# A change to a kernel

A Trainium2 kernel in raw Bass. Each change is traced through the code before it is run; then its result is given, and at the end why.

## The inputs

From the reference program:

~~~python
D_MODEL = 1024
BATCH = 1
SEQ = 1024
DEPTH = 1
HEAD_DIM = 64
FOX_HEADS = 8
SWA_HEADS = 8
SWA_KV_HEADS = 2
SWA_GROUP = SWA_HEADS // SWA_KV_HEADS
FOX_W = FOX_HEADS * HEAD_DIM
SWA_QW = SWA_HEADS * HEAD_DIM
SWA_KVW = SWA_KV_HEADS * HEAD_DIM
MIX_WIDTH = FOX_W + SWA_QW
WINDOW = 128
Q_BLOCK = 128
ROPE_THETA = 10000.0
OFF_FQ = 0
OFF_FK = OFF_FQ + FOX_W
OFF_FV = OFF_FK + FOX_W
OFF_FF = OFF_FV + FOX_W
OFF_SQ = OFF_FF + FOX_HEADS
OFF_SK = OFF_SQ + SWA_QW
OFF_SV = OFF_SK + SWA_KVW
IN_COLS = OFF_SV + SWA_KVW
PEER_HEADS = 8
N_KEYS = 128
N_EXPERTS = N_KEYS * N_KEYS
PEER_DKEY = 256
PEER_HALF = PEER_DKEY // 2
PEER_TOPK = 16
PEER_TOK_BLOCK = 128
LN_EPS = 1e-5
ALPHA = (2.0 * DEPTH) ** 0.25
BETA = (8.0 * DEPTH) ** -0.25
kernel_name = "hymba_fox_swa_sink_peer_deepnorm"
_drawn_inputs = setup_inputs
def setup_inputs(seed: int = 0) -> dict:
    key = jax.random.key(seed)
    ks = jax.random.split(key, 14)
    f32 = jnp.float32
    nrm = lambda k, shape: jax.random.normal(k, shape, dtype=f32)
    x = nrm(ks[0], (BATCH, SEQ, D_MODEL))
    w_in = nrm(ks[1], (DEPTH, D_MODEL, IN_COLS)) * D_MODEL ** -0.5
    b_forget = 0.1 * nrm(ks[2], (DEPTH, FOX_HEADS))
    swa_sinks = 0.1 * nrm(ks[3], (DEPTH, SWA_HEADS))
    w_out = nrm(ks[4], (DEPTH, MIX_WIDTH, D_MODEL)) * MIX_WIDTH ** -0.5 * BETA
    ln1_g = 1.0 + 0.01 * nrm(ks[5], (DEPTH, D_MODEL))
    ln1_b = 0.01 * nrm(ks[6], (DEPTH, D_MODEL))
    w_query = nrm(ks[7], (DEPTH, D_MODEL, PEER_HEADS * PEER_DKEY)) * D_MODEL ** -0.5
    sub_keys = nrm(ks[8], (DEPTH, PEER_HEADS, 2, N_KEYS, PEER_HALF)) * PEER_HALF ** -0.5
    expert_u = nrm(ks[9], (DEPTH, N_EXPERTS, D_MODEL)) * D_MODEL ** -0.5
    expert_v = nrm(ks[10], (DEPTH, N_EXPERTS, D_MODEL)) * BETA
    ln2_g = 1.0 + 0.01 * nrm(ks[11], (DEPTH, D_MODEL))
    ln2_b = 0.01 * nrm(ks[12], (DEPTH, D_MODEL))
    return {"x": x, "w_in": w_in, "b_forget": b_forget, "swa_sinks": swa_sinks, "w_out": w_out,
            "ln1_g": ln1_g, "ln1_b": ln1_b, "w_query": w_query, "sub_keys": sub_keys,
            "expert_u": expert_u, "expert_v": expert_v, "ln2_g": ln2_g, "ln2_b": ln2_b}
def setup_inputs(seed=0):
    import zlib
    import numpy as np
    out = dict(_drawn_inputs(seed))
    spreads = {}
    factors = {'swa_sinks': 51.754, 'ln2_g': 32.004, 'ln2_b': 32.65}
    for name, (base, spread) in spreads.items():
        noise = np.random.default_rng([zlib.crc32(name.encode()), seed]).standard_normal(out[name].shape)
        drawn = base * np.exp(spread * noise) if base else spread * noise
        out[name] = __import__('jax').numpy.asarray(drawn.astype(out[name].dtype))
    for name, factor in factors.items():
        out[name] = (out[name] * factor).astype(out[name].dtype)
    return out
~~~

## The kernel

This version passes the check below. Parts that the changes do not touch are left out, as marked.

~~~python
from contextlib import ExitStack
from dataclasses import dataclass
import numpy as np
import concourse.bass as bass
from concourse import mybir
P = 128
D_MODEL = 1024
SEQ = 1024
KD = D_MODEL // P
TILES = SEQ // P
HEAD_DIM = 64
FOX_HEADS = 8
SWA_HEADS = 8
PAIRS = FOX_HEADS // 2
N_KEYS = 128
PEER_HEADS = 8
TOPK = 16
# ... lines 18 to 20 left out
GATHERED = 3
# ... lines 22 to 26 left out
PICKS = SHARE * GATHERED
TAKES = 2 * TURNS * PICKS
RING = 6
LN_EPS = 1e-5
ALPHA = 2.0 ** 0.25
SCALE = HEAD_DIM ** -0.5
# ... lines 33 to 41 left out
HALVES = ((0, (DENSE + 1) // 2), ((DENSE + 1) // 2, DENSE // 2))
# ... lines 43 to 63 left out
PROBS = 4
# ... lines 65 to 86 left out
def newton_rstd(dve, moments, std, rstd, tmp, moments_done, n_moments, std_done, n_std, step, n):
# ... lines 88 to 90 left out
    dve.tensor_scalar(tmp, moments[:, 1:2], LN_EPS, -0.5, ALU.add, ALU.mult).then_inc(step, 1)
    dve.wait_ge(step, n + 2)
    dve.scalar_tensor_tensor(tmp, tmp, rstd, rstd, ALU.mult, ALU.mult).then_inc(step, 1)
# ... lines 94 to 96 left out
    dve.tensor_tensor(rstd, rstd, tmp, ALU.mult).then_inc(step, 1)
    dve.wait_ge(step, n + 5)
@dataclass
class LocalAttention:
    q_t: list
    sk_t: object
    sv_rows: object
# ... lines 104 to 106 left out
def attention_phase(nc, x_t, w_fox, w_swa, w_skv, w_forget, b_forget, sinks, w_out, consts, mixed_t, neg_c_rows, wide,
                    early, x1_t, ident, iota, local):
    with ExitStack() as ctx:
        sb = lambda name, shape, dt=F32: ctx.enter_context(nc.sbuf_tensor("att_" + name, shape, dt))
        sem = lambda name: ctx.enter_context(nc.semaphore(name))
        xt = wide.rearrange("p c n -> p (c n)").bitcast(BF16).rearrange("p (h c n) -> p h c n", h=2, c=KD)
        flat = lambda at, size: early[:, at:at + size]
        w_raw = flat(0, 3 * KD * P).rearrange("p (j c n) -> p j c n", j=3, c=KD)
        at = 3 * KD * P
        w_pair = flat(at, 6 * KD * P).bitcast(BF16).rearrange("p (k h j c n) -> p k h j c n", k=2, h=2, j=3, c=KD)
        w_o_raw = [flat(at + D_MODEL * c, D_MODEL) for c in range(6)] + [flat(D_MODEL * c, D_MODEL) for c in (1, 2)]
        at += 6 * KD * P
        w_sq = flat(at, 2 * KD * P).bitcast(BF16).rearrange("p (k h c n) -> p k h c n", k=2, h=2, c=KD)
        at += 2 * KD * P
        probs = flat(at, PROBS * SEQ).rearrange("p (k n) -> p k n", k=PROBS)
        raw = flat(at + PROBS * SEQ, SEQ)
# ... lines 123 to 135 left out
        sk_t, sv_rows = local.sk_t, local.sv_rows
        rope_tmp = sb("rope_tmp", [P, SEQ])
        probs_t = sb("probs_t", [P, 2, SEQ])
        neg_max = sb("neg_max", [P, PROBS, 2])
        row_sum = sb("row_sum", [P, PROBS, 2])
# ... lines 141 to 143 left out
        w_kv_raw = probs[:, 0:2].rearrange("p j (c n) -> p j c n", c=KD)
        w_k = (probs[:, 2].bitcast(BF16).rearrange("p (h c n) -> p h c n", h=2, c=KD))
# ... lines 146 to 150 left out
        zeros = probs_t[0:FOX_HEADS, 0]
        s_psum = [ctx.enter_context(nc.psum_tensor(f"s_psum{k}", [P, 2, 512], F32)) for k in range(2)]
        t_psum = [ctx.enter_context(nc.psum_tensor(f"t_psum{k}", [P, 512], F32)) for k in range(2)]
        o_psum = ctx.enter_context(nc.psum_tensor("a_o_psum", [P, P], F32))
        p_psum = ctx.enter_context(nc.psum_tensor("p_psum", [P, 512], F32))
# ... lines 156 to 170 left out
        exp_done, turned, turn_copied = sem("exp_done"), sem("turned"), sem("turn_copied")
        inv_done, normed, pv_done = sem("inv_done"), sem("normed"), sem("pv_done")
        out_hi, out_copied = sem("out_hi"), sem("out_copied")
# ... lines 174 to 176 left out
        with nc.Block() as block:
            @block.sync
            def _(sp):
# ... lines 180 to 183 left out
                for group, (first, count) in enumerate(X_GROUPS[1:], 1):
                    for c in range(first, first + count):
# ... lines 186 to 189 left out
                sp.dma_start(ident[:, :], consts["ident"]).then_inc(const_in, 16)
# ... lines 191 to 197 left out
                def store(pair):
                    sp.wait_ge(out_copied, TILES * (pair + 1))
# ... lines 200 to 203 left out
                def swap(pair):
                    for half in range(2):
                        part = slice(half * 512, half * 512 + 512)
# ... lines 207 to 240 left out
            def _(pe):
# ... lines 242 to 245 left out
                def project_fox(pair, kp, first, last):
                    for piece in range(first, last):
# ... lines 248 to 264 left out
                def project_swa(pair, kp, first, last):
                    for piece in range(first, last):
# ... lines 267 to 299 left out
                for t in range(TILES):
                    mm = pe.transpose(s_psum[1][0:FOX_HEADS, t // 4, t % 4 * P:t % 4 * P + P], f_rows[:, t], ident)
# ... lines 302 to 305 left out
                for t in range(TILES):
                    mm = pe.transpose(t_psum[0][:, t * FOX_HEADS:(t + 1) * FOX_HEADS], c_row[:, t * P:(t + 1) * P],
                                      ident[0:FOX_HEADS, 0:FOX_HEADS])
                mm.then_inc(first_made, 1)
                def scores(pair, kp, u):
# ... lines 311 to 316 left out
                    for half in range((length + 511) // 512):
                        n = min(512, length - half * 512)
                        for hh in range(2):
                            rows = slice(HEAD_DIM * hh, HEAD_DIM * hh + HEAD_DIM)
# ... lines 321 to 326 left out
                def turn(pair, u):
                    qb, n = query_block(pair, u), UNITS * pair + u
                    pe.wait_ge(normed, n + 1)
                    if past(n):
                        pe.wait_ge(turn_copied, n)
                    for b in range(qb + 1):
                        mm = pe.transpose(t_psum[b // 4][:, b % 4 * P:b % 4 * P + P],
                                          probs[:, u % PROBS, b * P:(b + 1) * P], ident[:, :])
                    mm.then_inc(turned, 1)
                def values(pair, kp, m):
# ... lines 337 to 340 left out
                    if past(n):
                        pe.wait_ge(out_copied, n)
                    for b in range(qb + 1):
                        for hh in range(2):
                            dims = slice(HEAD_DIM * hh, HEAD_DIM * hh + HEAD_DIM)
                            mm = pe.matmul(o_psum[dims, :], v_rows[kp][:, b, dims],
                                           probs_t[:, hh, b * P:(b + 1) * P], start=(b == 0), stop=(b == qb))
                    mm.then_inc(pv_done, 1)
                def project(pair, kp, last, first, end):
                    if last:
                        for piece in range(first, end):
                            pair = piece // (2 * KD)
                            project_swa(pair, pair % 2, piece % (2 * KD), piece % (2 * KD) + 1)
                    else:
                        project_fox(pair + 1, 1 - kp, first, end)
# ... lines 356 to 378 left out
            def _(dve):
                for c in range(KD):
                    dve.wait_ge(x_hi, c + 1)
                    dve.tensor_tensor(xt[:, 1, c], x_raw[:, c], xt[:, 0, c], ALU.subtract).then_inc(x_lo, 1)
                    if c == 0:
                        dve.wait_ge(w_hi, 1)
                        dve.tensor_tensor(w_k[:, 1], w_kv_raw[:, 0], w_k[:, 0], ALU.subtract).then_inc(w_lo, 1)
                dve.wait_ge(w_hi, 3)
                dve.tensor_tensor(w_vf[:, 1, :, 0:P], w_kv_raw[:, 1], w_vf[:, 0, :, 0:P], ALU.subtract
                                  ).then_inc(w_lo, 1)
                dve.tensor_tensor(w_vf[:, 1, :, P:VF], w_f_raw[:, :, :], w_vf[:, 0, :, P:VF], ALU.subtract
                                  ).then_inc(w_lo, 1)
                dve.wait_ge(const_in, 16 * 8)
                dve.tensor_copy(ident16[:, :], ident[:, :]).then_inc(const_made, 1)
                dve.tensor_copy(masks16[:, :], masks[:, :]).then_inc(const_made, 1)
                dve.tensor_scalar(neg_sink[:, :, :], sink[:, :, :], -1.0, None, ALU.mult).then_inc(const_made, 1)
                dve.memset(zeros, 0.0).then_inc(const_made, 1)
                dve.wait_ge(first_copied, 1)
                dve.tensor_tensor(sk_t[:, :], raw[:, :], cos[:, :], ALU.mult).then_inc(rope_step, 1)
# ... lines 398 to 400 left out
                dve.tensor_scalar(f_tmp, f_flat, -1.0, None, ALU.mult).then_inc(f_step, 1)
# ... lines 402 to 405 left out
                dve.tensor_tensor(rope_tmp[:, :], s_flat[1], sin[:, :], ALU.mult).then_inc(rope_step, 1)
# ... lines 407 to 409 left out
                dve.tensor_tensor(f_flat, f_tmp, f_flat, ALU.subtract).then_inc(f_step, 1)
# ... lines 411 to 414 left out
                def copy_out(pair, kp, m):
# ... lines 416 to 419 left out
                    cols = slice(qb * P, (qb + 1) * P)
                    dve.tensor_copy(pair_out[:, kp, 0, cols], o_psum[:, :]).then_inc(out_hi, 1)
                    dve.wait_ge(out_hi, TILES * pair + m + 1)
                    dve.tensor_tensor(pair_out[:, kp, 1, cols], o_psum[:, :], pair_out[:, kp, 0, cols], ALU.subtract
                                      ).then_inc(out_copied, 1)
                def rope(pair, half):
                    n = 2 * pair + half
                    part = slice(half * 512, half * 512 + 512)
                    dve.wait_ge(chunk_copied, FOX_CHUNKS * PAIRS + SWA_CHUNKS * pair + half + 1)
                    dve.tensor_tensor(local.q_t[pair][:, part], raw[:, part], cos[:, part], ALU.mult).then_inc(rope_step, 1)
                    dve.wait_ge(shifted_in[half], 64 * (pair + 1))
                    dve.tensor_tensor(rope_tmp[:, part], rope_tmp[:, part], sin[:, part], ALU.mult).then_inc(rope_step, 1)
# ... lines 432 to 434 left out
                def bias_and_max(pair, u):
# ... lines 436 to 443 left out
                    dve.scalar_tensor_tensor(
                        probs[:, u % PROBS, 0:length],
# ... lines 446 to 449 left out
                    dve.tensor_reduce(neg_max[:, u % PROBS, 0:1], probs[:, u % PROBS, 0:length], AX.X, ALU.max,
                                      negate=True).then_inc(max_done, 1)
                def w_o_low(c):
                    dve.wait_ge(w_o_hi, c + 1)
                    dve.tensor_tensor(xt[:, 1, c], w_o_raw[c], xt[:, 0, c], ALU.subtract).then_inc(w_o_lo, 1)
                def normalise(pair, u):
                    n, length = UNITS * pair + u, (query_block(pair, u) + 1) * P
                    dve.wait_ge(exp_done, n + 1)
                    dve.reciprocal(row_sum[:, u % PROBS, 0:1], row_sum[:, u % PROBS, 0:1]).then_inc(inv_done, 1)
                    dve.wait_ge(inv_done, n + 1)
                    dve.tensor_scalar(probs[:, u % PROBS, 0:length], probs[:, u % PROBS, 0:length],
                                      row_sum[:, u % PROBS, 0:1], None, ALU.mult).then_inc(normed, 1)
                def normalise_ahead(pair, u, last):
                    if u + 1 < UNITS:
                        normalise(pair, u + 1)
                    elif not last:
                        normalise(pair + 1, 0)
# ... lines 467 to 496 left out
                normalise(0, 0)
# ... lines 498 to 500 left out
            def _(pool):
                for n in range(2 * PAIRS):
# ... lines 503 to 514 left out
                    pool.tensor_tensor(split[:, 1], raw_w, split[:, 0], ALU.subtract).then_inc(pair_lo, 1)
                pool.wait_ge(rope_step, 6 * PAIRS + 2)
                for c in range(OUT_LOW_BY_POOL):
                    pool.wait_ge(w_o_hi, c + 1)
                    pool.tensor_tensor(xt[:, 1, c], w_o_raw[c], xt[:, 0, c], ALU.subtract).then_inc(w_o_lo, 1)
            @block.scalar
            def _(act):
                def copy_chunk(pair, kp, chunk):
                    act.wait_ge(chunk_done, FOX_CHUNKS * pair + chunk + 1)
                    bank, half = chunk_bank(pair, chunk), chunk % 2
                    part = slice(half * 512, half * 512 + 512)
# ... lines 526 to 533 left out
                def copy_raw(pair, half):
# ... lines 535 to 537 left out
                    part = slice(half * 512, half * 512 + 512)
                    act.activation(raw[:, part], p_psum[:, :], ACT.Copy, scale=SCALE).then_inc(chunk_copied, 1)
                for c in range(KD):
                    for group, (first, count) in enumerate(X_GROUPS):
                        if c == first:
# ... lines 543 to 553 left out
                for k, bank in enumerate(vf_psum):
                    tiles = slice(VF_TILES * k, min(VF_TILES * (k + 1), TILES))
                    act.activation(f_rows[:, tiles], bank[:, 0:tiles.stop - tiles.start, P:VF], ACT.Copy
                                   ).then_inc(first_copied, 1)
                for k, bank in enumerate(vf_psum):
                    tiles = slice(VF_TILES * k, min(VF_TILES * (k + 1), TILES))
                    act.activation(sv_rows[:, tiles], bank[:, 0:tiles.stop - tiles.start, 0:P], ACT.Copy
# ... lines 561 to 570 left out
                def exponentials(pair, u):
                    length = (query_block(pair, u) + 1) * P
                    act.wait_ge(max_done, UNITS * pair + u + 1)
                    act.activation(probs[:, u % PROBS, 0:length], probs[:, u % PROBS, 0:length], ACT.Exp,
                                   bias=neg_max[:, u % PROBS, 0:1], accum_out=row_sum[:, u % PROBS, 0:1]
                                   ).then_inc(exp_done, 1)
                def copy_turned(pair, u):
# ... lines 578 to 582 left out
                    for bank in range((blocks + 3) // 4):
                        width = min(4, blocks - 4 * bank) * P
                        cp = act.activation(probs_t[:, u % 2, bank * 512:bank * 512 + width],
                                            t_psum[bank][:, 0:width], ACT.Copy)
                    cp.then_inc(turn_copied, 1)
                def attend(pair, kp, last=False):
                    for u in range(UNITS):
                        if u + 1 < UNITS:
                            exponentials(pair, u + 1)
                        elif not last:
                            exponentials(pair + 1, 0)
# ... lines 594 to 604 left out
                exponentials(0, 0)
                for pair in range(PAIRS):
                    attend(pair, pair % 2, last=pair == PAIRS - 1)
def mix_phase(nc, mixed_t, x_rows, ln1_g, ln1_b, w_query, sub_keys, x1_rows, x1_split, wide, early, x1_t, ident,
              keys, local, g_psum, q_done):
    units = TILES * PAIRS
    with ExitStack() as ctx:
        sb = lambda name, shape, dt=F32: ctx.enter_context(nc.sbuf_tensor("mx_" + name, shape, dt))
        sem = lambda name: ctx.enter_context(nc.semaphore("mx_" + name))
        w_q = early.rearrange("p (s c n) -> p s c n", s=SETS, c=KD)
        w_o = wide.rearrange("p c n -> p (c n)").bitcast(BF16).rearrange("p (h c n) -> p h c n", h=2, c=KD)
        sq_t, sk_t, sv_rows = local.q_t, local.sk_t, local.sv_rows
        ident16, masks16, neg_sink = local.ident16, local.masks16, local.neg_sink
        mixed = sb("mixed", [P, 2, 2, PAIRS, P], BF16)
        near = sb("near", [P, 2, 2, PAIRS, P], BF16)
        rows = sb("rows", [P, 2, D_MODEL])
        split = sb("split", [P, 2, 2, KD, P], BF16)
# ... lines 622 to 628 stand in the diff
        std, rstd, newton = sb("std", [P, 1]), sb("rstd", [P, 1]), sb("newton", [P, 1])
        acc = [ctx.enter_context(nc.psum_tensor(f"mx_acc{k}", [P, D_MODEL], F32)) for k in range(2)]
        t_psum = ctx.enter_context(nc.psum_tensor("mx_t_psum", [P, 4 * P], F32))
        o_psum = ctx.enter_context(nc.psum_tensor("mx_o_psum", [P, 2, P], F32))
        ln_in, keys_in, sets_in = sem("ln_in"), sem("keys_in"), sem("sets_in")
        mixed_in = [sem(f"mixed_in{k}") for k in range(2)]
# ... lines 635 to 642 stand in the diff
        x1_t_ready, hi_ready, lo_ready = sem("x1_t_ready"), sem("hi_ready"), sem("lo_ready")
        x1_stored = [sem(f"x1_stored{k}") for k in range(2)]
        split_stored = [sem(f"split_stored{k}") for k in range(2)]
        def window(n):
            t = n // PAIRS
            first = P * max(t - 1, 0)
            return t, n % PAIRS, first, (t + 1) * P - first
        MIX = PAIRS // 2
        NORM, TURN, STEPS = MIX + PAIRS, MIX + 2 * PAIRS - 1, units + PAIRS + 1
        with nc.Block() as block:
# ... lines 653 to 685 left out
            def _(pe):
                def score(n):
                    t, j, first, width = window(n)
                    if n > 0:
                        pe.wait_ge(exp_done, n)
                    for g in range(2):
                        rows_of = slice(HEAD_DIM * g, HEAD_DIM * g + HEAD_DIM)
                        pe.matmul(g_psum[:, g, 0:width], sq_t[j][rows_of, t * P:(t + 1) * P],
                                  sk_t[rows_of, first:first + width], start=True, stop=True)
                    for g in range(2):
                        mm = pe.matmul(g_psum[:, g, 0:width], ident16, masks16[:, 2 * P - width:2 * P],
# ... lines 697 to 703 stand in the diff
                        if n < PAIRS and b % 2:
                            continue
                        mm = pe.transpose(t_psum[:, b * P:(b + 1) * P], probs[:, n % 2, b * P:(b + 1) * P], ident)
                    mm.then_inc(probs_turned, 1)
# ... lines 708 to 725 stand in the diff
                        if t >= 2:
                            pe.wait_ge(hi_ready, t - 1)
                    if c >= PAIRS:
                        pe.wait_ge(out_copied, PAIRS * t + c - PAIRS + 1)
                    for a, b in ((0, 0), (0, 1), (1, 0)):
                        left = mixed[:, t % 2, a, c] if c < PAIRS else near[:, t % 2, a, c - PAIRS]
                        for half in range(2):
                            mm = pe.matmul(acc[t % 2][:, half * 512:half * 512 + 512], left,
# ... lines 734 to 737 left out
                def turn_x1(t):
                    pe.wait_ge(x1_done, t + 1)
                    for c in range(KD):
                        mm = pe.transpose(acc[t % 2][:, c * P:(c + 1) * P], rows[:, t % 2, c * P:(c + 1) * P], ident)
                    mm.then_inc(turned, 1)
                def first_queries(first, last):
                    pe.wait_ge(sets_in, 16 * 4)
                    pe.wait_ge(x1_t_ready, DENSE + 1)
                    for unit in range(first, last):
                        for c in range(KD):
                            mm = pe.matmul(g_psum[:, unit // 4, unit % 4 * P:unit % 4 * P + P], w_q[:, unit, c],
                                           x1_t[:, c, DENSE * P:(DENSE + 1) * P],
                                           start=(c == 0), stop=(c == KD - 1))
                        if unit % 4 == 3:
                            mm.then_inc(q_done, 1)
                score(0)
                for n in range(STEPS):
# ... lines 755 to 762 stand in the diff
                        turn_x1((n - TURN) // PAIRS)
                    if 0 <= mixed_tile < TILES:
                        mix(mixed_tile, c)
                    if n < units:
                        values(n)
                    if 0 <= mixed_tile < TILES:
                        mix(mixed_tile, c + 1)
                first_queries(0, 4)
                turn_x1(TILES - 1)
                first_queries(4, 8)
            @block.vector
# ... lines 774 to 785 stand in the diff
                    dve.wait_ge(scored, n + 1)
                    dve.tensor_reduce(neg_max[:, k], g_psum[:, :, 0:width], AX.X, ALU.max, negate=True
                                      ).then_inc(max_step, 1)
                    dve.wait_ge(max_step, n + 1)
# ... lines 790 to 808 stand in the diff
                        dve.wait_ge(rows_in[t % 2], 16 * (t // 2 + 1))
                        dve.wait_ge(mix_done, t + 1)
                        dve.scalar_tensor_tensor(row, row, ALPHA, acc[t % 2][:, :], ALU.mult, ALU.add
                                                 ).then_inc(summed, 1)
                        dve.wait_ge(summed, t + 1)
                        dve.bn_stats(stats[:, 0], row[:, 0:512])
                        dve.bn_stats(stats[:, 1], row[:, 512:1024]).then_inc(stats_done, 1)
                        dve.wait_ge(stats_done, t + 1)
                        dve.nop(nofuse=True)
                        dve.bn_aggr(moments[:, :], stats[:, :, :]).then_inc(moments_done, 1)
                    elif stage_no == 1:
                        newton_rstd(dve, moments[:, :], std[:, :], rstd[:, :], newton[:, :],
                                    moments_done, t + 1, std_done, t + 1, rstd_step, 5 * t)
                    else:
                        if t == 0:
                            dve.wait_ge(ln_in, 32)
                        dve.scalar_tensor_tensor(row, row, moments[:, 0:1], ln_g[:, :], ALU.subtract, ALU.mult
                                                 ).then_inc(centred, 1)
                        dve.wait_ge(centred, t + 1)
# ... lines 828 to 842 stand in the diff
                    width = window(n)[3]
                    act.wait_ge(probs_turned, n + 1)
                    if n > 0:
                        act.wait_ge(values_done, n)
                    act.activation(probs_t[:, :].rearrange("p (g n) -> p g n", g=2)[:, :, 0:width],
                                   t_psum[:, :].rearrange("p (g n) -> p g n", g=2)[:, :, 0:width],
                                   ACT.Copy).then_inc(turn_copied, 1)
                def exponentials(n):
                    width, k = window(n)[3], n % 2
                    act.wait_ge(gap_made, n + 1)
                    if n >= 2:
                        act.wait_ge(probs_turned, n - 1)
                    for g in range(2):
                        act.activation(probs[:, k, g * 256:g * 256 + width], g_psum[:, g, 0:width],
                                       ACT.Exp, bias=neg_max[:, k, g:g + 1], accum_out=row_sum[:, k, g:g + 1])
                    act.activation(sink_exp[:, k], sink_exp[:, k], ACT.Exp).then_inc(exp_done, 1)
# ... lines 859 to 869 left out
                    if t >= 2:
                        act.wait_ge(split_stored[k], 16 * (t // 2))
                    for half in range(2):
                        cp = act.activation(split[:, k, 0, 4 * half:4 * half + 4], source[:, 4 * half:4 * half + 4],
                                            ACT.Copy)
                    cp.then_inc(hi_ready, 1)
                act.wait_ge(eps_set, 1)
                exponentials(0)
# ... lines 878 to 887 stand in the diff
            @block.gpsimd
            def _(pool):
                for t in range(TILES):
                    pool.wait_ge(x1_t_ready, t + 1)
                    pool.wait_ge(hi_ready, t + 1)
                    pool.tensor_tensor(split[:, t % 2, 1], x1_t[:, :, t * P:(t + 1) * P], split[:, t % 2, 0],
                                       ALU.subtract).then_inc(lo_ready, 1)
def routing_phase(nc, gates, gates_late, pick_index, pick_gate, wide, early, x1_t, ident, iota, keys, gates_psum, q_done,
                  load_early, stage_stored, fetch_early, h_psum, xs_in, u_in, u_hi_done, u_lo_done, h_done, load_third_u,
                  u_blocks, h_early, pre_stored):
    with ExitStack() as ctx:
        sem = lambda name: ctx.enter_context(nc.semaphore(name))
        def tiles_in(scope):
            return lambda name, shape, dt=F32: scope.enter_context(nc.sbuf_tensor("rt_" + name, shape, dt))
        w_q = early.rearrange("p (s c n) -> p s c n", s=SETS, c=KD)
        t_psum = [ctx.enter_context(nc.psum_tensor(f"r_t_psum{k}", [P, 512], F32)) for k in range(2)]
        s_psum = [ctx.enter_context(nc.psum_tensor(f"r_s_psum{k}", [P, 512], F32)) for k in range(2)]
        g_psum = [gates_psum[:, k].rearrange("p (j n) -> p j n", n=N_KEYS) for k in range(2)]
        sb = tiles_in(ctx)
# ... lines 907 to 911 left out
        FEW = 4
# ... lines 913 to 926 left out
        HOTS = 2
# ... lines 928 to 938 left out
        cand_made, cand_step, pair_step, low_placed, halved, soft_step, exp_done = (
# ... lines 940 to 944 left out
        SLOTS = P // BATCH
        POOL_BOTH, POOL_LOW = (0, 1, 2, 15), (4, 5, 6, 7, 8)
# ... lines 947 to 959 left out
        def by_pair(row):
            pairs = row.rearrange("p (j two) -> p j two", two=2)
# ... lines 962 to 972 left out
        with nc.Block() as block:
# ... lines 974 to 1010 left out
            def _(pe):
# ... lines 1012 to 1030 left out
                def turn_picks(d, scored):
                    pe.wait_ge(picked_ready, d + GATHERED + 1)
                    pe.wait_ge(s_copied, scored)
                    for j in range(3):
                        mm = pe.transpose(s_psum[0][:, j * P:(j + 1) * P], picked[:, j], ident)
# ... lines 1036 to 1050 left out
                def pre(k, first, last):
                    for piece in range(first, last):
# ... lines 1053 to 1057 left out
                        t, width = HALVES[half]
                        mm = pe.matmul(h_psum[:, half, 0:width * P], u_pre[:, k % 2, c * P:(c + 1) * P],
                                       x1_t[:, c, t * P:(t + width) * P], start=(c == 0), stop=(c == KD - 1))
# ... lines 1061 to 1114 left out
            def _(act):
# ... lines 1116 to 1130 left out
                def copy_pre(k, half):
# ... lines 1132 to 1134 left out
                    t, width = HALVES[half]
                    act.activation(h_out[:, t * P:(t + width) * P], h_psum[:, half, 0:width * P], ACT.Copy
# ... lines 1137 to 1142 left out
                def softmax(t):
                    act.wait_ge(soft_step, 3 * t + 1)
                    act.activation(best[:, :, :], best[:, :, :], ACT.Exp).then_inc(exp_done, 1)
# ... lines 1146 to 1201 left out
            def _(pool):
                def products(t):
# ... lines 1204 to 1206 left out
                    for i0, i1, js in ((0, FEW, TOPK), (FEW, TOPK, FEW)):
                        at, shape = i0 * TOPK, [P, PEER_HEADS, i1 - i0, js]
                        op = pool.tensor_tensor(
                            cand[:, :, at:at + (i1 - i0) * js].rearrange("p h (i j) -> p h i j", j=js),
# ... lines 1211 to 1218 left out
                def gate_batch(d, m):
                    n, slot, first = SLOTS * d + m, m % HOTS, 0 if m in POOL_BOTH else 1
                    pool.wait_ge(high_made, n + 1)
                    pool.tensor_tensor(hot[:, slot, 2 + first:4],
                                       hot[:, slot, 0].unsqueeze(1).broadcast_to(
                                           [P, 2 - first, BATCH // 2, N_KEYS, 2]),
                                       by_pair(gates_t[:, m, first:2].rearrange("p k n -> p (k n)")).rearrange(
                                           "p (k j) n two -> p k j n two", k=2 - first), ALU.mult
                                       ).then_inc(hot_by_pool, 1)
                def step(d):
                    t = d + GATHERED
                    pool.wait_ge(picks_copied, d)
                    pool.tensor_tensor(gates_t[:, :, 1], gate_t[:, :].rearrange("p (m n) -> p m n", n=BATCH),
                                       gates_t[:, :, 0], ALU.subtract).then_inc(gate_split, 1)
# ... lines 1233 to 1254 left out
            def _(dve):
# ... lines 1256 to 1308 left out
                def find_low(t):
                    first, width = FEW * TOPK - FEW * FEW, PEER_HEADS * TOPK
                    dve.wait_ge(cand_step, 5 * t + 5)
                    dve.nop(nofuse=True)
                    dve.tensor_scalar(pair_u[:, 1], pos[:, :], float(first), float(first), ALU.max, ALU.subtract
# ... lines 1314 to 1319 left out
                    dve.tensor_tensor(best[:, :, :], best[:, :, :],
                                      gate_sum[:, :].unsqueeze(2).broadcast_to([P, PEER_HEADS, TOPK]),
                                      ALU.subtract).then_inc(soft_step, 1)
# ... lines 1323 to 1327 left out
                    dve.tensor_scalar(pair_f[:, :, :], pair_i[:, 0], -float(FEW), -float(first), ALU.mult, ALU.add
                                      ).then_inc(pair_step, 1)
                    dve.wait_ge(pair_step, 6 * t + 5)
                    dve.scalar_tensor_tensor(pair_f[:, :, :], pair_i[:, 0], -float(TOPK), pair_f[:, :, :], ALU.mult, ALU.max
# ... lines 1332 to 1341 left out
                    dve.tensor_tensor(found[:, 1], found[:, 1], top_i[:, 1].unsqueeze(2).broadcast_to(
                        [P, TOPK, TOPK, PEER_HEADS]), ALU.mult).then_inc(find_dve, 1)
                def find_high(t):
# ... lines 1345 to 1350 left out
                    dve.tensor_tensor(found[:, 0], found[:, 0], top_i[:, 0].unsqueeze(2).broadcast_to(
                        [P, TOPK, TOPK, PEER_HEADS]), ALU.mult).then_inc(find_dve, 1)
# ... lines 1353 to 1364 left out
                def sum_gates(t):
                    dve.wait_ge(exp_done, t + 1)
                    dve.tensor_reduce(gate_sum[:, :], best[:, :, :], AX.X, ALU.add).then_inc(soft_step, 1)
                def pick_gates(t):
# ... lines 1369 to 1372 left out
                    dve.tensor_tensor(picked[:, 2].rearrange("p (h k) -> p h k", k=TOPK), best[:, :, :],
                                      gate_sum[:, :].unsqueeze(2).broadcast_to([P, PEER_HEADS, TOPK]),
                                      ALU.mult).then_inc(picked_ready, 1)
# ... lines 1376 to 1394 left out
                def keep_picks(t):
                    dve.wait_ge(picked_ready, t + 1)
                    dve.scalar_tensor_tensor(pick_index[:, t], picked[:, 0], float(N_KEYS), picked[:, 1],
                                             ALU.mult, ALU.add)
                    dve.tensor_copy(pick_gate[:, t], picked[:, 2]).then_inc(kept, 1)
                    dve.wait_ge(kept, t + 1)
                def one_hots(d, m):
# ... lines 1402 to 1415 left out
                    dve.tensor_tensor(hot[:, slot, 2:2 + halves],
                                      hot[:, slot, 0].unsqueeze(1).broadcast_to([P, halves, BATCH // 2, N_KEYS, 2]),
                                      by_pair(gates_t[:, m, 0:halves].rearrange("p k n -> p (k n)")).rearrange(
                                          "p (k j) n two -> p k j n two", k=halves), ALU.mult).then_inc(hot_made, 1)
# ... lines 1420 to 1445 left out
EARLY = DENSE * 2 * KD * P // 2 + 4 * D_MODEL
# ... lines 1447 to 1449 left out
HALF = D_MODEL // 2
# ... lines 1451 to 1454 left out
def early_blocks(early):
    at = DENSE * KD * P
    return (early[:, at:at + 2 * D_MODEL].rearrange("p (k n) -> p k n", k=2),
            early[:, at + 2 * D_MODEL:at + 4 * D_MODEL].rearrange("p (k n) -> p k n", k=V_RING))
# ... lines 1459 to 1462 left out
def early_rows(early):
    at = EARLY + 2 * KD * P
    return [early[:, at + r * D_MODEL:at + (r + 1) * D_MODEL] for r in range(EARLY_ROWS)]
# ... lines 1466 to 1469 left out
def split_u_low(dve, u_raw, u_split, arrived, hi_done, lo_done, b):
    dve.wait_ge(arrived[b % 2], 16 * (b // 2 + 1))
    dve.wait_ge(hi_done, b + 1)
    dve.tensor_tensor(u_split[:, b % 2, 1], u_raw[:, b % 2].rearrange("p (c n) -> p c n", c=KD),
                      u_split[:, b % 2, 0], ALU.subtract).then_inc(lo_done, 1)
def u_products(pe, bank, u_split, xs, k, c, halves):
    for part in range(2):
        for xpart in range(2 - part):
            for half in halves:
                first, width = HALVES[half]
                mm = pe.matmul(bank(half)[:, 0:width * P], u_split[:, k, part, c],
                               xs[:, first:first + width, xpart, c, :],
                               start=(c == 0 and part == 0 and xpart == 0), stop=(c == KD - 1 and part == 1))
    return mm
def fetch_row(pool, row, source, pick_index, tile, at, arrived):
    pool.indirect_dma_start(row, None, source, bass.IndirectOffsetOnAxis(ap=pick_index[:, tile, at:at + 1], axis=0)
# ... lines 1486 to 1491 left out
def expert_phase(nc, u_blocks, v_blocks, u_rows, v_rows, gates, gates_late, ln2_g, ln2_b, out,
# ... lines 1493 to 1514 left out
    with ExitStack() as ctx:
        sb = lambda name, shape, dt: ctx.enter_context(nc.sbuf_tensor(name, shape, dt))
        sem = lambda name: ctx.enter_context(nc.semaphore(name))
# ... lines 1518 to 1538 left out
        o_psum = [g_psum[:, k] for k in range(2)] + [
            ctx.enter_context(nc.psum_tensor(f"o_psum{t}", [P, HALF], F32))[:, :] for t in range(2, DENSE)]
        h_spare = ctx.enter_context(nc.psum_tensor("h_spare", [P, 512], F32))
# ... lines 1542 to 1551 left out
        scaled, rows_done, out_stored = sem("scaled2"), sem("rows_done2"), sem("out_stored")
# ... lines 1553 to 1557 left out
        with nc.Block() as block:
            @block.sync
            def _(sp):
# ... lines 1561 to 1575 left out
                def refill(i, r=0, first=False, end=False):
                    for q in range(SPAN):
# ... lines 1578 to 1589 left out
                        if first and q % 2 == 1 and q // 2 < DENSE:
                            load_rows_of_x1(sp, GATHERED + q // 2, GATHERED + q // 2 + 1)
                        if first and q == 2 * DENSE + 1:
                            sp.dma_start(ln_g[:, :], ln2_g.partition_broadcast(P)).then_inc(ln_in, 16)
                        if first and q == 2 * DENSE + 3:
# ... lines 1595 to 1615 left out
                for i in range(PERIODS):
                    refill(i, first=i == 0, end=i == LAST)
# ... lines 1618 to 1622 left out
            def _(act):
# ... lines 1624 to 1626 left out
                def gelu(b):
# ... lines 1628 to 1635 left out
                    for half, (first, width) in enumerate(HALVES if b in UP_INDEX else ()):
                        op = act.activation(act_out[:, b % 2, first * P:(first + width) * P],
                                            h_bank(b, half)[:, 0:width * P], ACT.Gelu)
# ... lines 1639 to 1708 left out
            def _(dve):
                dve.memset(eps[:, :], LN_EPS).then_inc(eps_set, 1)
                def gate_block(b):
# ... lines 1712 to 1716 left out
                    dve.tensor_tensor(rows, rows, gate[:, g % 2, :, q, :], ALU.mult).then_inc(gated, 1)
                def split_w_lo(b):
                    slot = w_slot(b // SPAN, b % SPAN)
                    dve.wait_ge(w_hi_done, b + 1)
                    dve.tensor_tensor(w_split[:, slot, 1], act_out[:, b % 2], w_split[:, slot, 0], ALU.subtract
# ... lines 1722 to 1725 left out
                def split_v_lo(m):
# ... lines 1727 to 1729 left out
                    dve.tensor_tensor(v_split[:, k, 1], v_raw[:, k], v_split[:, k, 0], ALU.subtract
                                      ).then_inc(v_lo_done, 1)
                def add(n, t):
# ... lines 1733 to 1741 left out
                    row = acc[:, GATHERED + t, half * HALF:(half + 1) * HALF]
                    dve.scalar_tensor_tensor(row, row, ALPHA if n < 2 else 1.0, o_psum[t], ALU.mult, ALU.add
                                             ).then_inc(o_added, 1)
                def take(n):
                    tile, i, k, row = n % GATHERED, n // PICKS, n % PICKS // GATHERED, fetched[n % RING]
                    dve.wait_ge(fetched_in[n % RING], 16 * (n // RING + 1))
                    if n < TAKES // 2:
                        dve.tensor_tensor_reduce(row, row, acc[:, tile], 1.0, 0.0,
                                                 ALU.mult, ALU.add, dots[:, k, tile:tile + 1]).then_inc(row_used, 1)
                    else:
                        dve.wait_ge(row_used, n - GATHERED + 1)
                        dve.scalar_tensor_tensor(acc[:, tile], row, dots[:, k, tile:tile + 1], acc[:, tile],
                                                 ALU.mult, ALU.add).then_inc(row_used, 1)
# ... lines 1755 to 1779 left out
                def scale_gathered():
                    dve.wait_ge(row_used, TAKES // 2)
                    for tile in range(GATHERED):
                        dve.tensor_scalar(acc[:, tile], acc[:, tile], ALPHA, None, ALU.mult).then_inc(weigh_step, 1)
                def weigh():
                    dve.wait_ge(dots_gelu, 1)
                    dve.tensor_tensor(dots_all[:, :, :], dots_all[:, :, :], pick_gate[:, :, :], ALU.mult
# ... lines 1787 to 1817 left out
                def scale_rows(t):
                    dve.wait_ge(mean_made, t + 1)
                    dve.scalar_tensor_tensor(acc[:, t], acc[:, t], neg_mean[:, t:t + 1], ln_g[:, :], ALU.add, ALU.mult
                                             ).then_inc(scaled, 1)
                def root(t):
# ... lines 1823 to 1825 left out
                    dve.tensor_scalar(tmp, squares[:, t:t + 1], -0.5 / D_MODEL, -0.5 * LN_EPS, ALU.mult, ALU.add
                                      ).then_inc(rstd_step, 1)
                    dve.wait_ge(rstd_step, 4 * t + 2)
                    dve.scalar_tensor_tensor(tmp, tmp, r, r, ALU.mult, ALU.mult).then_inc(rstd_step, 1)
                    dve.wait_ge(rstd_step, 4 * t + 3)
                    dve.scalar_tensor_tensor(r, tmp, 1.5, r, ALU.add, ALU.mult).then_inc(rstd_step, 1)
                def finish(t):
                    dve.wait_ge(scaled, t + 1)
                    dve.wait_ge(rstd_step, 4 * t + 4)
                    dve.scalar_tensor_tensor(acc[:, t], acc[:, t], rstd[:, t:t + 1], ln_b[:, :], ALU.mult, ALU.add
# ... lines 1836 to 1864 left out
            def _(pe):
# ... lines 1866 to 1879 left out
                def block_of_tile(r, half, q, t):
                    k = (SPAN * half + q) % V_RING
                    for part, vpart in ((0, 0), (0, 1), (1, 0)):
                        mm = pe.matmul(o_psum[t], w_split[:, w_slot(r, q), part, t * P:(t + 1) * P],
# ... lines 1884 to 1919 left out
def shape_constants():
    token = np.arange(SEQ, dtype=np.float32)
    half = HEAD_DIM // 2
# ... lines 1923 to 1925 left out
    for d in range(P):
        rot[d + half if d % HEAD_DIM < half else d - half, d] = 1.0
    q, k = np.arange(P)[:, None], np.arange(P)[None, :]
    masks = np.concatenate([np.where(k > q, 0.0, LOW), np.where(k <= q, 0.0, LOW)], 1).astype(np.float32)
    return {
        "ident": np.eye(P, dtype=np.float32),
        "rot": rot,
        "cos": np.tile(np.cos(angle).astype(np.float32), (P // half, 1)),
        "sin": np.tile(np.sin(angle).astype(np.float32), (P // half, 1)) * np.where(
            np.arange(P) % HEAD_DIM < half, -1, 1).astype(np.float32)[:, None],
# ... lines 1936 to 1940 left out
def laid_out(x, w_in, b_forget, swa_sinks, w_out, ln1_g, ln1_b, w_query, sub_keys, expert_u, expert_v,
             ln2_g, ln2_b):
    fox = FOX_HEADS * HEAD_DIM
    w, x = w_in[0], x[0]
    swa = 3 * fox + FOX_HEADS
    skv = swa + SWA_HEADS * HEAD_DIM
    beside = (np.arange(SWA_HEADS * HEAD_DIM).reshape(2, PAIRS, HEAD_DIM).transpose(1, 0, 2)).ravel()
# ... lines 1948 to 1970 left out
def build(nc, dram, out):
# ... lines 1972 to 1979 left out
    with ExitStack() as ctx:
        sb = lambda name, shape, dt=F32: ctx.enter_context(nc.sbuf_tensor(name, shape, dt))
        sem = lambda name: ctx.enter_context(nc.semaphore(name))
# ... lines 1983 to 2003 left out
        def fetch_early(pool):
            for n, row in enumerate(early_rows(early)):
                fetch_row(pool, row, dram["u_rows"], pick_index, n % GATHERED, n // GATHERED, fetched_in[n])
        def load_rows_of_x1(sp, first, last):
            for t in range(first, last):
                sp.dma_start(wide[:, t], x1_rows[(DENSE + t) % TILES]
                             ).then_inc(acc_in if t < GATHERED else dense_in, 16)
        with ExitStack() as routing, ExitStack() as attention:
            rt = lambda name, shape, dt=F32: routing.enter_context(nc.sbuf_tensor(name, shape, dt))
            at = lambda name, shape, dt=F32: attention.enter_context(nc.sbuf_tensor(name, shape, dt))
            x1_t, keys = rt("x1_t", [P, KD, SEQ])[:, :, :], rt("keys", [P, SETS, N_KEYS])[:, :, :]
            ident, iota = rt("ident_sb", [P, P])[:, :], rt("iota_sb", [P, N_KEYS])[:, :]
            q_done = routing.enter_context(nc.semaphore("q_done"))
            local = LocalAttention(
                q_t=[at(f"sq_t{j}", [P, SEQ])[:, :] for j in range(PAIRS)], sk_t=at("sk_t", [P, SEQ])[:, :],
                sv_rows=at("sv_rows", [P, TILES, P])[:, :, :], ident16=at("ident16", [P, P], BF16)[:, :],
# ... lines 2020 to 2023 left out
            g_psum = ctx.enter_context(nc.psum_tensor("g_psum", [P, 2, 512], F32))
# ... lines 2025 to 2046 left out
~~~

## The check

Each version is built for the chip and then run in the instruction-level simulator with its race detector on. The run must end, and the outputs must be finite and agree with the reference within bounds. A version can fail by a data race, a semaphore race, a deadlock, NaN or inf, wrong values, a read of memory that it has not written, or a refusal by the build. The simulator fills memory that was never written with NaN and refuses most reads of bytes that still belong to an earlier tile.

## Change 1, to the kernel above

~~~diff
--- before.py
+++ after.py
@@ -622,7 +622,6 @@
         ln_g, ln_b = sb("ln_g", [P, D_MODEL]), sb("ln_b", [P, D_MODEL])
         probs = sb("probs", [P, 2, 4 * P])
         probs_t = sb("probs_t", [P, 4 * P])
-        o_rows = sb("o_rows", [P, P])
         neg_max, row_sum, sink_exp = sb("neg_max", [P, 2, 2]), sb("row_sum", [P, 2, 2]), sb("sink_exp", [P, 2, 2])
         eps = sb("eps", [P, 1])
         stats, moments = sb("stats", [P, 2, 6]), sb("moments", [P, 2])
@@ -635,8 +634,8 @@
         rows_in = [sem(f"rows_in{k}") for k in range(2)]
         scored, max_step, neg_max_made, gap_made = sem("scored"), sem("max_step"), sem("neg_max_made"), sem("gap_made")
         exp_done, probs_turned, turn_copied = sem("exp_done"), sem("probs_turned"), sem("turn_copied")
-        sum_step, inv_made, values_done, out_scaled = sem("sum_step"), sem("inv_made"), sem("values_done"), sem("out_scaled")
-        out_turned, out_high, out_copied = sem("out_turned"), sem("out_high"), sem("out_copied")
+        sum_step, inv_made, normed, values_done = sem("sum_step"), sem("inv_made"), sem("normed"), sem("values_done")
+        out_high, out_copied = sem("out_high"), sem("out_copied")
         eps_set, mix_done, summed, stats_done = sem("eps_set"), sem("mix_done"), sem("summed"), sem("stats_done")
         moments_done, std_done, rstd_step = sem("moments_done"), sem("std_done"), sem("rstd_step")
         centred, x1_done, turned = sem("centred"), sem("x1_done"), sem("turned")
@@ -697,7 +696,7 @@
                                        start=False, stop=True, skip_group_check=True)
                     mm.then_inc(scored, 1)
                 def turn_probs(n):
-                    pe.wait_ge(exp_done, n + 1)
+                    pe.wait_ge(normed, n + 1)
                     if n > 0:
                         pe.wait_ge(turn_copied, n)
                     for b in range(4):
@@ -708,18 +707,14 @@
                 def values(n):
                     t, j, first, width = window(n)
                     pe.wait_ge(turn_copied, n + 1)
-                    if n > 0:
-                        pe.wait_ge(out_copied, n)
-                    for g in range(2):
-                        cols = slice(HEAD_DIM * g, HEAD_DIM * g + HEAD_DIM)
-                        for b in range(width // P):
-                            at = (2 * g + b) * P
-                            mm = pe.matmul(o_psum[:, 0, cols], probs_t[:, at:at + P],
-                                           sv_rows[:, first // P + b, cols], start=(b == 0), stop=(b == width // P - 1))
+                    if n > 1:
+                        pe.wait_ge(out_copied, n - 1)
+                    for b in range(width // P):
+                        for g in range(2):
+                            dims, at = slice(HEAD_DIM * g, HEAD_DIM * g + HEAD_DIM), (2 * g + b) * P
+                            mm = pe.matmul(o_psum[dims, n % 2], sv_rows[:, first // P + b, dims],
+                                           probs_t[:, at:at + P], start=(b == 0), stop=(b == width // P - 1))
                     mm.then_inc(values_done, 1)
-                def turn_out(n):
-                    pe.wait_ge(out_scaled, n + 1)
-                    pe.transpose(o_psum[:, 1], o_rows[:, :], ident).then_inc(out_turned, 1)
                 def mix(t, c):
                     if c == 0:
                         pe.wait_ge(mixed_in[t % 2], 16 * (t // 2 + 1))
@@ -755,8 +750,6 @@
                     mixed_tile, c = (n - MIX) // PAIRS, 2 * ((n - MIX) % PAIRS)
                     if n < units:
                         turn_probs(n)
-                    if 0 < n <= units:
-                        turn_out(n - 1)
                     if n + 1 < units:
                         score(n + 1)
                     if n >= TURN and (n - TURN) % PAIRS == 0 and (n - TURN) // PAIRS < TILES - 1:
@@ -774,12 +767,12 @@
             def _(dve):
                 def copy_out(n):
                     t, j = n // PAIRS, n % PAIRS
-                    dve.wait_ge(out_turned, n + 1)
+                    dve.wait_ge(values_done, n + 1)
                     if j == 0 and t >= 2:
                         dve.wait_ge(mix_done, t - 1)
-                    dve.tensor_copy(near[:, t % 2, 0, j], o_psum[:, 1]).then_inc(out_high, 1)
+                    dve.tensor_copy(near[:, t % 2, 0, j], o_psum[:, n % 2]).then_inc(out_high, 1)
                     dve.wait_ge(out_high, n + 1)
-                    dve.tensor_tensor(near[:, t % 2, 1, j], o_psum[:, 1], near[:, t % 2, 0, j], ALU.subtract
+                    dve.tensor_tensor(near[:, t % 2, 1, j], o_psum[:, n % 2], near[:, t % 2, 0, j], ALU.subtract
                                       ).then_inc(out_copied, 1)
                 def maxima(n):
                     (t, j, _, width), k = window(n), n % 2
@@ -790,19 +783,17 @@
                     dve.tensor_tensor(neg_max[:, k], neg_max[:, k], neg_sink[:, j], ALU.min).then_inc(neg_max_made, 1)
                     dve.wait_ge(neg_max_made, n + 1)
                     dve.tensor_tensor(sink_exp[:, k], neg_max[:, k], neg_sink[:, j], ALU.subtract).then_inc(gap_made, 1)
-                def scale_out(n):
-                    k = n % 2
+                def normalise(n):
+                    k, width = n % 2, window(n)[3]
                     dve.wait_ge(exp_done, n + 1)
                     dve.tensor_tensor(row_sum[:, k], row_sum[:, k], sink_exp[:, k], ALU.add).then_inc(sum_step, 1)
                     dve.wait_ge(sum_step, n + 1)
                     dve.reciprocal(row_sum[:, k], row_sum[:, k]).then_inc(inv_made, 1)
-                    dve.wait_ge(values_done, n + 1)
                     dve.wait_ge(inv_made, n + 1)
                     for g in range(2):
-                        cols = slice(HEAD_DIM * g, HEAD_DIM * g + HEAD_DIM)
-                        scaled = dve.tensor_scalar(o_rows[:, cols], o_psum[:, 0, cols], row_sum[:, k, g:g + 1], None,
-                                                   ALU.mult)
-                    scaled.then_inc(out_scaled, 1)
+                        row = probs[:, k, g * 256:g * 256 + width]
+                        scaled = dve.tensor_scalar(row, row, row_sum[:, k, g:g + 1], None, ALU.mult)
+                    scaled.then_inc(normed, 1)
                 def norm(t, stage_no):
                     row = rows[:, t % 2]
                     if stage_no == 0:
@@ -828,15 +819,16 @@
                         dve.scalar_tensor_tensor(row, row, rstd[:, :], ln_b[:, :], ALU.mult, ALU.add).then_inc(x1_done, 1)
                 dve.memset(eps[:, :], LN_EPS).then_inc(eps_set, 1)
                 maxima(0)
+                normalise(0)
                 for n in range(STEPS):
                     if 0 < n <= units:
                         copy_out(n - 1)
                     if n + 1 < units:
                         maxima(n + 1)
-                    if n < units:
-                        scale_out(n)
                     if n >= NORM and (n - NORM) % PAIRS < 3:
                         norm((n - NORM) // PAIRS, (n - NORM) % PAIRS)
+                    if n + 1 < units:
+                        normalise(n + 1)
             @block.scalar
             def _(act):
                 def copy_turned(n):
@@ -878,10 +870,10 @@
                 for n in range(STEPS):
                     if n < units:
                         copy_turned(n)
+                    if n + 1 < units:
+                        exponentials(n + 1)
                     if n > NORM and (n - NORM) % PAIRS == 1:
                         root((n - NORM) // PAIRS)
-                    if n + 1 < units:
-                        exponentials(n + 1)
                     if n >= TURN and (n - TURN) % PAIRS == 0 and (n - TURN) // PAIRS < TILES - 1:
                         copy_x1((n - TURN) // PAIRS)
                 copy_x1(TILES - 1)
~~~

### Trace

1. The hunks, in order.
- 622: the SBUF tile `o_rows` is removed.
- 635: `out_scaled` and `out_turned` go, `normed` is added.
- 697: `turn_probs` waits on `normed >= n+1` in place of `exp_done >= n+1`.
- 708: `values` swaps its operands, writes `o_psum[dims, n % 2]`, puts `b` outside `g`, and waits on `out_copied >= n-1` for `n > 1`. `turn_out` is removed with its wait on `out_scaled`.
- 755: the call of `turn_out` leaves the TensorE loop.
- 774: `copy_out` waits on `values_done` and reads `o_psum[:, n % 2]`.
- 790: `scale_out` becomes `normalise`, which scales `probs[:, k]` in place and increments `normed`.
- 828: VectorE runs `normalise(0)` first and `normalise(n + 1)` at the end of each step.
- 878: ScalarE runs `exponentials(n + 1)` before `root`.

2. Constants. PAIRS = 4, units = 32, MIX = 2, NORM = 6, TURN = 9, STEPS = 37. `window(0)` gives first 0, width 128; `window(4)` first 0, width 256; `window(31)` t = 7, first 768, width 256.

3. Are the new matmul operands legal and right? `sv_rows[:, first // P + b, dims]` is [128 keys, 64], `probs_t[:, at:at + P]` is [128 keys, 128 queries], both fp32 in SBUF. The output is [64, 128] at partition 0 or 64, the transposed form that `turn_out` used to produce. For n = 31 the tiles read are 6 and 7, inside `TILES` = 8. The groups g = 0 and g = 1 interleave in one bank but on partitions 0-63 and 64-127. The Trainium skill, "PSUM — Partial Sum Buffer", states that groups in different quadrants of one bank are independent, so each `start=(b == 0)` clears only bits in its own quadrants of the bank. The result equals the old one up to rounding.

4. Does `normalise` touch valid bytes in order? `exponentials(n)` writes `probs[:, k, g * 256:g * 256 + width]` and increments `exp_done` on its last activation; `normalise(n)` waits `exp_done >= n+1` and reads the same ranges, 128 wide for n < 4. `turn_probs(n)` waits `normed >= n+1` and skips odd blocks for `n < PAIRS`. The next write of slot k, `exponentials(n+2)`, waits `probs_turned >= n+1`, which follows `normed >= n+1`, so `probs` and `row_sum` are free by then. `maxima(n+2)` rewrites `sink_exp[:, k]` after `normalise(n)`, whose waits on `sum_step` and `inv_made` close the read. `score(n+1)` keeps its own wait on `exp_done >= n+1`. No fault here.

5. Is there a cycle of waits? TensorE step n: `turn_probs(n)`, `score(n+1)`, `turn_x1`, `mix`, `values(n)`, `mix`. VectorE step n: `copy_out(n-1)`, `maxima(n+1)`, `norm`, `normalise(n+1)`. ScalarE step n: `copy_turned(n)`, `exponentials(n+1)`, `root`, `copy_x1`.
- `turn_probs(n)` needs `normalise(n)`, the end of VectorE step n-1, which needs `exponentials(n)` of ScalarE step n-1, which needs `maxima(n)` and so `score(n)` of TensorE step n-1.
- Step 7: `norm(0, 1)` waits on `std_done` from `root(0)`, which now stands after `exponentials(8)`. That needs `maxima(8)`, issued before `norm` in the same VectorE step. The body of `root` is left out.
- Step 6: `norm(0, 0)` waits `mix_done >= 1`. Tile 0 is mixed in steps 2 to 5, with c = 6, 7 in step 5; c = 7 needs `out_copied >= 4`, from `copy_out(3)` in VectorE step 4.
- Step 2: `mix(0, 0)` has c < 4 and no wait on `out_copied`. Step 4: c = 4 needs count 1, c = 5 count 2.
- Step 9: `turn_x1(0)` needs `x1_done >= 1` from VectorE step 8.
Every wait points to an earlier step or an earlier place in the same step, so the printed lines hold no deadlock.

6. Where do the two halves of `o_psum` lie? `mx_o_psum` is `[P, 2, P]` fp32: 2 × 128 × 4 = 1024 bytes a partition, half of one 2 KiB bank. If the tensor starts on a bank boundary, half 0 is bytes 0-511 and half 1 bytes 512-1023 of one bank. The phase holds `acc` 2 × 2 banks, `g_psum` 2, `t_psum` 1 and `o_psum` 1, which is all 8 banks. Only one bank remains for `o_psum`, so both halves share it.

7. How did the old code keep the engines apart in that bank? `values(n)` waited `out_copied >= n`, so `copy_out(n-1)` had finished reading half 1 before half 0 was written. `turn_out(n)` waited `out_scaled >= n+1`, after the reads of half 0, and `copy_out(n)` waited `out_turned`. TensorE and VectorE were never in the bank together, although they used different halves.

8. Is `values(n)` still ordered against `copy_out(n-1)`? Its waits are `turn_copied >= n+1` and `out_copied >= n-1`, and the second covers only `copy_out(n-2)`.
- n = 1: no wait on `out_copied`. `turn_copied >= 2` comes from `copy_turned(1)`, after `turn_probs(1)`, after `normed >= 2`, that is `normalise(1)` at the end of VectorE step 0. `copy_out(0)` opens VectorE step 1, after that increment. `score(2)` waits on `exp_done >= 2`, from `exponentials(1)`, which follows `maxima(1)` of VectorE step 0. No `mix` runs before step 2. Nothing that TensorE has waited on follows `copy_out(0)`.
- So `values(1)` writes `o_psum[0:64, 1]` and `o_psum[64:128, 1]` while `copy_out(0)` may read `o_psum[:, 0]` twice on all 128 partitions: same bank, all four quadrants, different columns.
- n = 16: mixed tile 3, c = 4, `mix` waits `out_copied >= 13`; `values` waits for 15; `copy_out(15)` brings the count to 16. Not ordered.
- n = 31: mixed tile 7, c = 2, no wait in the printed lines of `mix`; `values` waits for 30; `copy_out(30)` gives 31. Not ordered.
The Trainium skill, "PSUM — Partial Sum Buffer", states that a TensorE write and a VectorE read on one bank and quadrant collide even at disjoint columns, and that PSUM must be guarded by bank and not by address. This pair is a bank conflict with no semaphore between its sides.

9. Remaining places. `values(n)` against `copy_out(n-2)` on the same half is closed by `out_copied >= n-1`. `copy_out(n)` reads its half after `values_done >= n+1`. The `start` flag of `values(n)` clears bits of the bank, not data, so the other half keeps its values. `copy_turned(n)` still waits `values_done >= n` before rewriting `probs_t`. The write of `near` keeps its `mix_done` wait. The two `tensor_scalar` instructions of `normalise` write disjoint columns. Every wait on `normed` asks for a count from one engine only. SBUF use shrinks by 512 bytes a partition.

10. Weighing. The operands are legal, the waits have no cycle, and the arithmetic matches the old result. The one fault is the unordered pair of step 8, which lacks an ordering on every schedule from n = 1 on. The two use different columns, so values would stay right if the detector compared addresses only, and that is the remaining chance of a pass. The check counts a PSUM bank conflict as a data race, so the forecast is a race between `values(1)` and `copy_out(0)` in the bank of `mx_o_psum`.

Verdict before the run: it fails with a data race (chance of passing: 22 in 100).

### Result

The version failed with a data race.

~~~text
PsumBankConflict: PSUM bank conflict (core 0): PE WRITE(mx_o_psum) and the earlier DVE READ(mx_o_psum) both use PSUM bank 7, partitions 0-31, and nothing orders them: the earlier instruction is DVE instruction #389 and engine PE is only synchronized with DVE instructions through #387.
Prior Instruction I-5335 : DVE TensorTensor wait:S[mx_out_high]>=1 out=[dt.bfloat16@mx_near_set+512:[[2048, 128], [1, 128]]] in=[dt.float32@mx_o_psum_set:[[256, 128], [1, 128]], dt.bfloat16@mx_near_set:[[2048, 128], [1, 128]]] op=AluOpType.subtract  update:S[mx_out_copied]++1
Current Instruction I-4234 :  PE Matmult wait:S[mx_turn_copied]>=2 out=[dt.float32@mx_o_psum_set+128:[[256, 64], [1, 128]]] in=[dt.float32@mx_probs_t_set:[[512, 128], [1, 128]], dt.float32@sv_rows_set:[[1024, 128], [1, 64]]] start_tensor_calc=True stop_tensor_calc=True tile_size=(128, 64) tile_position=(0, 0) 
~~~

## Trying a fix

Step 8 found this pair: `values(1)`, after `mx_turn_copied` >= 2, writes bank 7, while instruction #389 is the subtract of `copy_out(0)` and PE knows DVE through #387 only. Step 6 leaves no spare bank, so `values(n)` needs `out_copied >= n`.

~~~diff
--- before.py
+++ after.py
@@ -708,6 +708,6 @@
                     t, j, first, width = window(n)
                     pe.wait_ge(turn_copied, n + 1)
-                    if n > 1:
-                        pe.wait_ge(out_copied, n - 1)
+                    if n > 0:
+                        pe.wait_ge(out_copied, n)
                     for b in range(width // P):
                         for g in range(2):
~~~

The subtract of `copy_out(n-1)` raises `out_copied` to n, so both reads of the bank end before `values(n)` writes. A cycle is the new risk, but `copy_out(n-1)` opens VectorE step n and needs only `values(n-1)` and, at j = 0, a tile mixed earlier. Increment n+1 follows `values(n)` through `values_done`. A fault in left-out lines that the first one hid remains possible. Chance of passing: 90 in 100.

The patched version passed the check.

The run confirms that with `out_copied >= n` the patched version ends without a race and with right values; it was not run on a chip. The fault is cured, since the wait covers both reads of `copy_out(n-1)`. Given up is the overlap of `values(n)` with `copy_out(n-1)`, so the index `n % 2` no longer buys anything. "needs only" passes over the subtract's own wait on `out_high` and over what VectorE's queue holds before `copy_out(n-1)`, such as `normalise(n)`, which waits on `exp_done`. The printed lines show no other place to mend.

## Why change 1 failed

The deciding rule is in the Trainium skill, "PSUM — Partial Sum Buffer": two engines on one bank and quadrant collide even at disjoint columns, so a second half inside the same bank is no second buffer. Before the change both halves were also used, protected by `pe.wait_ge(out_copied, n)` and the waits on `out_scaled` and `out_turned`.

A chip would be harmed whenever the two accesses overlap in time (not run): that page reports error 1004 and wrong data for colliding reads.

The trace in hindsight. Steps 6 and 8 decided it and hold: the bank layout, and the pair with its missing wait. The counts for n = 16 (13, 15, 16) and n = 31 (30, 31) recount correctly. The message settles two doubts: both halves lie in one bank, and the detector compares banks, not addresses alone, as step 10 left open. Step 5 rested on left-out lines (`root`, the tail of `mix`, the DMA queue), and the failing run stopped at n = 1. The patched version ran to its end with right values, which bears out the operands of step 3 and, with the stricter wait added, the absence of a deadlock.

To carry over. When a change double-buffers a PSUM tile by index and loosens a wait by one trip, add up the bytes per partition: where halves inside one 2 KiB bank share a 32-partition quadrant, a write of one half still has to be ordered against another engine's access to the other half.
